# A change to a kernel

A Trainium2 kernel in Tile for eight cores. Each change is traced through the code before it is run; then its result is given, and at the end why.

## The inputs

From the reference program:

~~~python
D_MODEL = 1024
BATCH = 1
SEQ = 256
DEPTH = 1
DEC_BATCH = 1
DEC_SEQ = 1024
PAST_LEN = 128
MIX_WIDTH = D_MODEL
ATTN_WIDTH = MIX_WIDTH // 2
CONV_WIDTH = MIX_WIDTH - ATTN_WIDTH
HEAD_DIM = 64
N_HEADS = ATTN_WIDTH // HEAD_DIM
DILATED_BRANCHES = ((128, 1), (512, 4), (2048, 16))
CONV_KERNEL = 31
D_FF = 2816
FFN_RESIDUAL_WEIGHT = 0.5
IN_PROJ_WIDTH = 3 * ATTN_WIDTH + 2 * CONV_WIDTH
RMS_EPS = 1e-6
LN_EPS = 1e-5
NEG_INF = -1e30
kernel_name = "hymba_longnet_conformer_encoder"
_drawn_inputs = setup_float32
def setup_float32(seed: int = 0) -> dict:
    key = jax.random.key(0)
    ks = jax.random.split(key, 24)
    f32 = jnp.float32
    def nrm(k, shape, scale):
        return jax.random.normal(k, shape, f32) * scale
    def gain(k, n):
        return 1.0 + 0.1 * jax.random.normal(k, (DEPTH, n), f32)
    return {
        "x_prompt": jax.random.normal(ks[0], (BATCH, SEQ, D_MODEL), f32),
        "x_sample": jax.random.normal(ks[1], (DEC_BATCH, DEC_SEQ, D_MODEL), f32),
        "ffn1_pre_g": gain(ks[2], D_MODEL),
        "ffn1_w_gu": nrm(ks[3], (DEPTH, D_MODEL, 2 * D_FF), D_MODEL ** -0.5),
        "ffn1_w_down": nrm(ks[4], (DEPTH, D_FF, D_MODEL), D_FF ** -0.5),
        "ffn1_post_g": gain(ks[5], D_MODEL),
        "mix_pre_g": gain(ks[6], D_MODEL),
        "w_in": nrm(ks[7], (DEPTH, D_MODEL, IN_PROJ_WIDTH), D_MODEL ** -0.5),
        "conv_w": nrm(ks[8], (DEPTH, CONV_KERNEL, 1, CONV_WIDTH), CONV_KERNEL ** -0.5),
        "conv_b": nrm(ks[9], (DEPTH, CONV_WIDTH), 0.02),
        "conv_ln_g": gain(ks[10], CONV_WIDTH),
        "conv_ln_b": nrm(ks[11], (DEPTH, CONV_WIDTH), 0.02),
        "w_out": nrm(ks[12], (DEPTH, MIX_WIDTH, D_MODEL), MIX_WIDTH ** -0.5),
        "mix_post_g": gain(ks[13], D_MODEL),
        "ffn2_pre_g": gain(ks[14], D_MODEL),
        "ffn2_w_gu": nrm(ks[15], (DEPTH, D_MODEL, 2 * D_FF), D_MODEL ** -0.5),
        "ffn2_w_down": nrm(ks[16], (DEPTH, D_FF, D_MODEL), D_FF ** -0.5),
        "ffn2_post_g": gain(ks[17], D_MODEL),
        "final_g": gain(ks[18], D_MODEL),
    }
def setup_float32(seed=0):
    import zlib
    import numpy as np
    out = dict(_drawn_inputs(seed))
    spreads = {}
    factors = {'conv_ln_b': 4.369}
    for name, (base, spread) in spreads.items():
        noise = np.random.default_rng([zlib.crc32(name.encode()), seed]).standard_normal(out[name].shape)
        drawn = base * np.exp(spread * noise) if base else spread * noise
        out[name] = __import__('jax').numpy.asarray(drawn.astype(out[name].dtype))
    for name, factor in factors.items():
        out[name] = (out[name] * factor).astype(out[name].dtype)
    return out
def setup_inputs():
    return {k: jnp.asarray(v).astype(jnp.bfloat16) for k, v in setup_float32(0).items()}
~~~

## The kernel

This version passes the check below. Parts that the changes do not touch are left out, as marked.

~~~python
import numpy as np
import ml_dtypes
import concourse.bass as bass
from concourse import mybir
from concourse.replica_groups import PhysicalAddress, get_dma_mask_from_physical, logical_to_physical_core_id
BF = mybir.dt.bfloat16
F32 = mybir.dt.float32
AF = mybir.ActivationFunctionType
ALU = mybir.AluOpType
AX = mybir.AxisListType
T = 160
TS = 128
TP = 32
NH = 8
GROUP = [list(range(8))]
def input_shard_spec():
    c = ("core_a", "core_b")
    return {"x_prompt": (None, c, None), "x_sample": (None, c, None), "ffn1_w_down": (None, "hbm", None)}
def _tables():
    bf = ml_dtypes.bfloat16
    neg = -1e30
    dtab = np.full((8, 128, 768), neg, np.float32)
# ... lines 23 to 44 left out
    ident = np.eye(128, dtype=np.float32).astype(bf)
# ... lines 46 to 48 left out
    return tab.reshape(8 * 128, 1792), ident, psl
def kernel(tc, ins, outs):
    with tc.manual_schedule(engines={mybir.EngineType.PE, mybir.EngineType.Activation}):
        _body(tc, ins, outs)
def _body(tc, ins, outs):
# ... lines 54 to 58 left out
    vd = nc.dram_tensor("vd", (10 * 128, 512), BF)
    vpd = nc.dram_tensor("vpd", (256, 512), BF)
    with tc.sbuf_pool(name="const", bufs=1) as cp, tc.sbuf_pool(name="wring", bufs=7) as wp, \
            tc.sbuf_pool(name="act", bufs=1) as ap, tc.sbuf_pool(name="work", bufs=2) as kp, \
            tc.psum_pool(name="ps", bufs=6) as ps, tc.psum_pool(name="pst", bufs=2) as pst:
        def ptile(name):
            return ps.tile([128, 512], F32, name="p_" + name, tag="p")
        def stile(name):
            return pst.tile([128, 512], F32, name="s_" + name, tag="s")
        def wtile(name):
            return wp.tile([128, 4096], BF, name=name, tag="w")
        nc.scalar.preload_act_table_set("natural_log_exp_and_others")
        pid_s = nc.sync.partition_id()
        mem = nc.sync.snap(pid_s % 2)
        x_1 = ap.tile([128, 1024], BF, name="x_1", tag="xo")
        x_2 = ap.tile([128, 1024], BF, name="x_2", tag="xq")
        x_3 = ap.tile([64, 1024], BF, name="x_3", tag="xp")
        xs, xpr = ins["x_sample"][0], ins["x_prompt"][0]
        ident = cp.tile([128, 128], BF, name="ident")
        vrow = cp.tile([128, 128], BF, name="vrow")
        crow = cp.tile([128, 128], BF, name="crow")
        psl = cp.tile([128, 2], F32, name="psl")
# ... lines 81 to 90 left out
        off = {}
# ... lines 92 to 110 left out
        def load_gu(wn, j):
            src = ins[wn][0].rearrange("(k p) n -> p k n", p=128)
            w = 512 if j < 5 else 256
            res = []
            for half in range(2):
                tv = wtile(f"{wn}_{j}_{half}")[:, :8 * w].rearrange("p (k n) -> p k n", k=8)
                c0 = half * 2816 + j * 512
                for k in range(0, 8, 4):
                    nc.sync.dma_start(out=tv[:, k:k + 4, :], in_=src[:, k:k + 4, c0:c0 + w])
                res.append(tv)
            return res
        def load_rows(wn, k0, n, ncol, tv=None):
            src = ins[wn][0].rearrange("(k p) n -> p k n", p=128)
            if tv is None:
                tv = wtile(f"{wn}_{k0}")[:, :n * ncol].rearrange("p (k n) -> p k n", k=n)
            for k in range(0, n, 2):
                m = min(2, n - k)
                nc.sync.dma_start(out=tv[:, k:k + m, :], in_=src[:, k0 + k:k0 + k + m, :])
            return [tv[:, k, :] for k in range(n)]
        def load_cols(wn, width, order):
            src = ins[wn][0].rearrange("(k p) n -> p k n", p=128)
            tiles = {}
            for c in order:
                tv = wtile(f"{wn}_{c}")[:, :8 * width].rearrange("p (k n) -> p k n", k=8)
                nc.sync.dma_start(out=tv, in_=src[:, :, c * width:(c + 1) * width])
                tiles[c] = tv
            return tiles
# ... lines 138 to 140 left out
        cdh = [ap.tile([128, 2, 31, 128], BF, name=f"cdiag{i}", tag=f"g16{'ab'[i]}") for i in range(2)]
        cdiag = [cdh[c // 2][:, c % 2] for c in range(4)]
        ones = cp.tile([128, 128], BF, name="ones")
        nc.vector.memset(ones[:], 1.0)
        eps = cp.tile([128, 2], F32, name="eps")
        nc.vector.memset(eps[:, 0:1], 1e-6)
        nc.vector.memset(eps[:, 1:2], 1e-5)
        g1 = cp.tile([128, 8], F32, name="g1")
# ... lines 149 to 151 left out
        hT = ap.tile([128, 8, 2 * T], BF, name="hT", tag="hT")
        xT = ap.tile([128, 8, T], F32, name="xT")
        sq0 = ap.tile([128, 8, 2 * T], BF, name="sq0", tag="ysb")
# ... lines 155 to 163 left out
        def rstd_row(sq_ap, nch, n, scale, e, name, tag="rstd", bufs=2, width=T):
            pp = stile(name)
            for k in range(nch):
                nc.tensor.matmul(pp[:, :n], lhsT=ones[:], rhs=sq_ap[:, k, :], start=(k == 0), stop=(k == nch - 1))
            r = kp.tile([128, width], F32, name="rstd", tag=tag, bufs=bufs)
            nc.scalar.activation(r[:, :n], pp[:, :n], AF.Ln, scale=scale, bias=eps[:, e:e + 1])
            nc.scalar.activation(r[:, :n], r[:, :n], AF.Exp, scale=-0.5)
            return r[:, :n]
        def rstd_col(sq_ap, n, name):
            pp = stile(name)
            for k in range(8):
                nc.tensor.matmul(pp[:n, 0:1], lhsT=sq_ap[:, k, :], rhs=ones[:, 0:1], start=(k == 0), stop=(k == 7))
            r = kp.tile([128, 1], F32, name="rcol", tag="rcol", bufs=3)
            nc.scalar.activation(r[:n], pp[:n, 0:1], AF.Ln, scale=1.0 / 1024, bias=eps[:n, 0:1])
            nc.scalar.activation(r[:n], r[:n], AF.Exp, scale=-0.5)
            return r
        act = ap.tile([128, 11, 2 * T], BF, name="act1", tag="big8")
        def swiglu_act(g, u, r, out, n):
            sg = kp.tile([128, 384], F32, name="sg", tag="sg")
            su = kp.tile([128, 384], F32, name="su", tag="su")
            nc.vector.tensor_tensor(sg[:, :n], g, r, ALU.mult)
            nc.scalar.activation(sg[:, :n], sg[:, :n], AF.Silu)
            nc.vector.tensor_tensor(su[:, :n], u, r, ALU.mult)
            nc.gpsimd.tensor_tensor(out, sg[:, :n], su[:, :n], ALU.mult)
        def gu1_mm(i):
            j, c = divmod(i, 4)
            pp = [ptile("g"), ptile("u")]
            for half in range(2):
                for k in range(8):
                    nc.tensor.matmul(pp[half][:, :2 * T], lhsT=gu1[j, half][:, k, c * 128:(c + 1) * 128], rhs=hT[:, k, :],
                                     start=(k == 0), stop=(k == 7))
            return pp
        def gu1_act(i, pp):
            swiglu_act(pp[0][:, :2 * T], pp[1][:, :2 * T], r0, act[:, i, :], 2 * T)
        pp_0 = gu1_mm(0)
        r0 = rstd_row(sq0, 8, 2 * T, 1.0 / 1024, 0, "r0", tag="r0", bufs=1, width=2 * T)
        gu1_act(0, pp_0)
        gu1_act(1, gu1_mm(1))
        vecs = cp.tile([128, 72], F32, name="vecs")
        cw = cp.tile([128, 124], BF, name="cw")
        pv = stile("vec")
        nc.tensor.transpose(pv[:].bitcast(BF)[:, :nvr], vrow[:nvr, :], ident[:nvr, :nvr])
        nc.vector.tensor_copy(vecs[:, :nvr], pv[:].bitcast(BF)[:, :nvr])
        pv2 = stile("cw")
        nc.tensor.transpose(pv2[:].bitcast(BF)[:, :124], crow[:124, :], ident[:124, :124])
        nc.vector.tensor_copy(cw[:], pv2[:].bitcast(BF)[:, :124])
        for hf in range(2):
            pt = stile("xr")
            pb = pt[:].bitcast(BF)
            for k in range(4):
# ... lines 214 to 216 left out
            nc.scalar.copy(xT[:, hf * 4:hf * 4 + 4, :], pb[:, :4 * T].rearrange("p (k t) -> p k t", k=4))
        def vec(name, c):
            return vecs[:, off[name] + c:off[name] + c + 1]
        hpost = cp.tile([128, 16], F32, name="hpost")
        nc.vector.tensor_scalar(hpost[:, :8], vecs[:, off["ffn1_post_g"]:off["ffn1_post_g"] + 8], 0.5, None, ALU.mult)
        nc.vector.tensor_scalar(hpost[:, 8:], vecs[:, off["ffn2_post_g"]:off["ffn2_post_g"] + 8], 0.5, None, ALU.mult)
        qcl = ap.tile([128, 4, 2, 516], BF, name="qcl", tag="hT")
        qw = ap.tile([128, 4, 2, 128], BF, name="qw")
        qp = ap.tile([128, 4, 2, 128], BF, name="qp")
        kT = ap.tile([128, 10, 4, T], BF, name="kT", tag="gat_a")
        ed = ap.tile([128, 10, 4, 60], BF, name="ed", tag="ed")
        zt = ap.tile([128, 512], BF, name="zt", tag="vs")
        idsl = cp.tile([128, NH, 128], BF, name="idsl")
        idp = cp.tile([128, 2, 128], BF, name="idp")
# ... lines 231 to 242 left out
        btab = cp.tile([128, 1792], BF, name="btab")
        nc.sync.dma_start(out=btab[:], in_=tab_d[bass.ds(pid_s * 128, 128), :])
        win = load_cols("w_in", 512, [4, 3, 1, 2, 0])
        for i in range(2, 11):
            gu1_act(i, gu1_mm(i))
            if i < 10:
                c, hf = divmod(i - 2, 2)
                t0, t1 = (0, 16) if hf == 0 else (16, 31)
                (nc.vector, nc.gpsimd)[hf].tensor_tensor(cdiag[c][:, t0:t1, :], ident[:].unsqueeze(1).to_broadcast([128, t1 - t0, 128]),
                                                         cw[:, t0 * 4 + c:t1 * 4:4].unsqueeze(2).to_broadcast([128, t1 - t0, 128]), ALU.mult)
        wout = load_rows("w_out", 0, 4, 1024) + load_rows("w_out", 4, 4, 1024)
        nc.scalar.preload_act_table_set("natural_log_exp_and_others")
        y_sb = ap.tile([128, 8, T], F32, name="y_sb", tag="ysb")
        def bc(r, m, n):
            return r.unsqueeze(1).to_broadcast([128, m, n])
        def both(out, a, b, op, split=5):
            nc.vector.tensor_tensor(out[:, :split, :], a[:, :split, :], b[:, :split, :], op)
            nc.gpsimd.tensor_tensor(out[:, split:, :], a[:, split:, :], b[:, split:, :], op)
        def gvec(name, n):
            return vecs[:, off[name]:off[name] + 8].unsqueeze(2).to_broadcast([128, 8, n])
        class Norm:
            def __init__(self, c0, n, gpost, gpre, hout, add=None):
                self.c0, self.n, self.gpre, self.hout, self.add = c0, n, gpre, hout, add
                self.cs = slice(c0, c0 + n)
                self.gp = gpost.unsqueeze(2).to_broadcast([128, 8, n])
                self.sq = kp.tile([128, 8, 128], BF, name="sqb", tag="sqb")[:, :, :n]
                self.yv = y_sb[:, :, self.cs]
            def evac(self, bank, o0, no):
                bv = bank[:, :no * self.n].rearrange("p (o t) -> p o t", o=no)
                os = slice(o0, o0 + no)
                if self.add is None:
                    nc.scalar.activation(self.sq[:, os, :], bv, AF.Square)
                    nc.vector.tensor_tensor(self.yv[:, os, :], bv, self.gp[:, os, :], ALU.mult)
                else:
                    nc.vector.tensor_tensor(self.yv[:, os, :], bv, self.add[:, os, :], ALU.add)
                    nc.scalar.activation(self.sq[:, os, :], self.yv[:, os, :], AF.Square)
                    nc.gpsimd.tensor_tensor(self.yv[:, os, :], self.yv[:, os, :], self.gp[:, os, :], ALU.mult)
            def st1(self):
                n, yv, xv = self.n, self.yv, xT[:, :, self.cs]
                r = bc(rstd_row(self.sq, 8, n, 1.0 / 1024, 0, "post"), 8, n)
                both(yv, yv, r, ALU.mult)
                both(xv, xv, yv, ALU.add)
                both(self.hout[:, :, self.cs], xv, gvec(self.gpre, n), ALU.mult)
                nc.scalar.activation(self.sq, xv, AF.Square)
            def row(self):
                self.r = rstd_row(self.sq, 8, self.n, 1.0 / 1024, 0, "pre", tag="rpre")
                return self.r
            def col(self):
                self.rc = rstd_col(self.sq, self.n, "prec")
                return self.rc
        def down(wk, srck, c0, n, o0, no, bank=None, ks=None, first=True, last=True):
            bank = bank or ptile("dn")
            ks = ks or range(len(wk))
            for o in range(no):
                for i, k in enumerate(ks):
                    nc.tensor.matmul(bank[:, o * n:(o + 1) * n], lhsT=wk[k][:, (o0 + o) * 128:(o0 + o + 1) * 128], rhs=srck(k)[:, c0:c0 + n],
                                     start=(first and i == 0 and (last or o == 0)), stop=(last and i == len(ks) - 1 and (first or o == no - 1)))
            return bank
        ysend_t = ap.tile([128, 8 * T], BF, name="ysend", tag="sqbuf")
        yr_t = ap.tile([128, 8 * T], BF, name="yr", tag="yr")
        def yblk(t, blk):
            return t[:, 8 * blk[0]:8 * (blk[0] + blk[1])].rearrange("p (o t) -> p o t", o=8)
        h2 = ap.tile([128, 8, T], BF, name="h2", tag="h")
        k_own = ap.tile([128, 4, T], BF, name="k_own")
        q_sb = ap.tile([128, 4, T], BF, name="q_sb")
        v_s = ap.tile([128, 512], BF, name="v_s", tag="vs")
        v_p = ap.tile([32, 512], BF, name="v_p")
        e_own = ap.tile([128, 4, 60], BF, name="e_own")
        glu_s = ap.tile([128, 4, 128], BF, name="glu_s")
        glu_b = ap.tile([128, 4, 5, 62], BF, name="glu_b")
        actk = lambda k: act[:, k, :]
        BA, BB = (0, 96), (96, 64)
        def peer(blk, b):
            c0, n = blk
            bank = down(dn1, actk, T + c0, n, 4 * b, 4)
            bv = bank[:, :4 * n].rearrange("p (o t) -> p o t", o=4)
            nc.scalar.copy(yblk(ysend_t, blk)[:, 4 * b:4 * b + 4, :], bv)
        def send(cc, si, blk):
            c0, n = blk
            for arm in tc.SwitchCoreId([mybir.EngineType.Pool], n=128):
                dst = logical_to_physical_core_id(arm.logical ^ 1)
                pa = PhysicalAddress.from_phys(dst)
                cc.remote_dma(yr_t[:, 8 * c0:8 * (c0 + n)], ysend_t[:, 8 * c0:8 * (c0 + n)], remote_sem=cc.sems[si], pid=pa.pnc, routing_id=pa.rid,
                              dma_engine_mask=get_dma_mask_from_physical(int(arm), dst))
            cc.wait_inc(cc.sems[si], 16, acquire=[yr_t[:, 8 * c0:8 * (c0 + n)]])
        def proj(wt, dst, blk):
            c0, n = blk
            for c in range(4):
                for k in range(8):
                    nc.tensor.matmul(dst[:, c * n:(c + 1) * n], lhsT=wt[:, k, c * 128:(c + 1) * 128], rhs=h2[:, k, c0:c0 + n],
                                     start=(k == 0), stop=(k == 7))
        def c4(t, n):
            return t[:, :4 * n].rearrange("p (c t) -> p c t", c=4)
        def sigmoid_tail(e):
            nc.vector.tensor_scalar(e, e, 1e37, 1.0, ALU.min, ALU.add)
            nc.scalar.activation(e, e, AF.Ln)
            nc.scalar.activation(e, e, AF.Exp, scale=-1.0)
        def gate_b(blk, r):
            n = blk[1]
            pb = ptile("gb")
            proj(win[4], pb, blk)
            eg = kp.tile([128, 384], F32, name="eg", tag="sg")
            nc.vector.tensor_tensor(c4(eg, n), c4(pb, n), bc(r, 4, n), ALU.mult)
            nc.scalar.activation(eg[:, :4 * n], eg[:, :4 * n], AF.Exp, scale=-1.0)
            sigmoid_tail(eg[:, :4 * n])
            return eg
        def gate_a(blk, r, eg, segs):
            n = blk[1]
            pa = ptile("ga")
            proj(win[3], pa, blk)
            ta = kp.tile([128, 384], F32, name="ta", tag="su")
            nc.vector.tensor_tensor(c4(ta, n), c4(pa, n), bc(r, 4, n), ALU.mult)
            for dst, a, b in segs:
                nc.vector.tensor_tensor(dst, c4(eg, n)[:, :, a:b], c4(ta, n)[:, :, a:b], ALU.mult)
        def keys(blk, r):
            c0, n = blk
            pk = ptile("k")
            proj(win[1], pk, blk)
            nc.vector.tensor_tensor(k_own[:, :, c0:c0 + n], c4(pk, n), bc(r, 4, n), ALU.mult)
        def queries(blk, r):
            c0, n = blk
            pq = ptile("q")
            proj(win[0], pq, blk)
            nc.vector.scalar_tensor_tensor(q_sb[:, :, c0:c0 + n], c4(pq, n), 0.125, bc(r, 4, n), ALU.mult, ALU.mult)
        def values(blk):
            c0, n = blk
            pv = ptile("v")
            for k in range(8):
                nc.tensor.matmul(pv[:n, :], lhsT=h2[:, k, c0:c0 + n], rhs=win[2][:, k, :], start=(k == 0), stop=(k == 7))
            return pv
        with tc.collective(replica_groups=GROUP, alternate_barrier_sems=True, shared_outs=[yr_t[:]], sems=2) as cc:
# ... lines 374 to 376 left out
            nA = Norm(*BA, hpost[:, 0:8], "mix_pre_g", h2, add=yblk(yr_t, BA))
            oa0 = down(dn1, actk, *BA, 0, 4)
            oa1 = down(dn1, actk, *BA, 4, 4)
            peer(BB, 0)
            nA.evac(oa0, 0, 4)
            nA.evac(oa1, 4, 4)
            peer(BB, 1)
            send(cc, 1, BB)
        nA.st1()
        nB = Norm(*BB, hpost[:, 0:8], "mix_pre_g", h2, add=yblk(yr_t, BB))
        ob0 = down(dn1, actk, *BB, 0, 4)
        ob1 = down(dn1, actk, *BB, 4, 4)
        rA = nA.row()
        cA = nA.col()
        nB.evac(ob0, 0, 4)
        nB.evac(ob1, 4, 4)
        egA = gate_b(BA, rA)
        nB.st1()
        gate_a(BA, rA, egA, [(glu_s[:, :, 0:96], 0, 96)])
        keys(BA, rA)
        rB = nB.row()
        cB = nB.col()
        pvA = values(BA)
        nc.scalar.activation(v_s[0:96, :], pvA[0:96, :], AF.Copy, scale=cA[0:96])
        nc.gpsimd.tensor_copy(e_own[:, :, 0:15], glu_s[:, :, 0:15])
        nc.gpsimd.tensor_copy(glu_b[:, :, 0, 15:62], glu_s[:, :, 0:47])
        nc.gpsimd.tensor_copy(glu_b[:, :, 1, :], glu_s[:, :, 17:79])
        egB = gate_b(BB, rB)
        gate_a(BB, rB, egB, [(glu_s[:, :, 96:128], 0, 32), (glu_b[:, :, 4, 15:47], 32, 64)])
        nc.vector.tensor_copy(e_own[:, :, 15:30], glu_s[:, :, 113:128])
        nc.vector.tensor_copy(e_own[:, :, 30:45], glu_b[:, :, 4, 15:30])
        nc.vector.tensor_copy(e_own[:, :, 45:60], glu_b[:, :, 4, 32:47])
        keys(BB, rB)
        pvB = values(BB)
        nc.scalar.activation(v_s[96:128, :], pvB[0:32, :], AF.Copy, scale=cB[0:32])
        nc.scalar.activation(v_p[:], pvB[32:64, :], AF.Copy, scale=cB[32:64])
        nc.vector.tensor_copy(glu_b[:, :, 2, :], glu_s[:, :, 49:111])
        nc.vector.tensor_copy(glu_b[:, :, 3, 0:47], glu_s[:, :, 81:128])
        vdm = vd[128:9 * 128, :]
        with tc.collective(replica_groups=GROUP, shared_outs=[kT[:, 1:9], vdm, vpd[:, :], ed[:, 1:9]], sems=4) as cc:
# ... lines 417 to 421 left out
            i3 = cc.remote_dma_broadcast_einops(vpd[:, :], v_p[:], remote_sem=cc.sems[2], repeat="R p f -> S (R p) f")
            cc.wait_inc(cc.sems[3], i4, acquire=[ed[:, 1:9]])
            cc.wait_inc(cc.sems[0], i1, acquire=[kT[:, 1:9]])
            cc.wait_inc(cc.sems[1], i2, acquire=[vdm])
            cc.wait_inc(cc.sems[2], i3, acquire=[vpd[:, :]])
        queries(BA, rA)
        queries(BB, rB)
        for c in range(4):
            for hf in range(2):
                rs = slice(64 * hf, 64 * hf + 64)
                nc.gpsimd.tensor_copy(qcl[rs, c, hf, :].rearrange("p (c k) -> p c k", k=129)[:, :, 0:128:4],
                                      q_sb[rs, c, :TS].rearrange("p (n c) -> p c n", c=4))
                nc.vector.tensor_copy(qw[rs, c, hf, :], q_sb[rs, c, :TS])
                hh = 2 * c + hf
                nc.vector.tensor_copy(qp[rs, c, hf, 32 * (hh % 4):32 * (hh % 4) + 32], q_sb[rs, c, TS:])
# ... lines 437 to 443 left out
        nc.vector.tensor_copy(glu_b[:, :, 4, 0:15], ed[:, bass.ds(pid_v, 1), :, 45:60].squeeze(1))
        nc.vector.tensor_copy(glu_b[:, :, 4, 47:62], ed[:, bass.ds(pid_v + 2, 1), :, 30:45].squeeze(1))
        kwin = ap.tile([128, 4, 128], BF, name="kwin")
        nc.vector.tensor_copy(kwin[:, :, 0:64], kT[:, bass.ds(pid_v + 2, 1), :, 0:64].squeeze(1))
        nc.vector.tensor_copy(kwin[:, :, 64:128], kT[:, bass.ds(pid_v, 1), :, 64:128].squeeze(1))
        vwin = ap.tile([128, 512], BF, name="vwin")
        vcl = ap.tile([128, 2, 4, 512], BF, name="vcl", tag="big8")
        vpt = ap.tile([128, 2, 512], BF, name="vpt", tag="xp")
# ... lines 452 to 455 left out
        oT = ap.tile([128, 4, T], BF, name="oT")
        c_sb = ap.tile([128, 4, T], F32, name="c_sb", tag="ed")
        c_bf = ap.tile([128, 4, T], BF, name="c_bf", tag="yr")
        def softmax(S, n):
            nm = kp.tile([128, 1], F32, name="nm", tag="nm", bufs=4)
            den = kp.tile([128, 1], F32, name="den", tag="den", bufs=4)
            nc.vector.tensor_reduce(nm[:], S[:, :n], AX.X, ALU.max, negate=True)
            P = kp.tile([128, 512], BF, name="P", tag="P", bufs=4)
            nc.scalar.activation(P[:, :n], S[:, :n], AF.Exp, bias=nm[:], accum_out=den[:])
            nc.vector.reciprocal(den[:], den[:])
            dg = kp.tile([128, 128], BF, name="dg", tag="dg", bufs=4)
            nc.vector.tensor_scalar(dg[:], ident[:], den[:], None, ALU.mult)
            return P, dg, n
        def transp(Pn):
            P, dg, n = Pn
            pt = ptile("pt")
            for b in range(n // 128):
                nc.tensor.matmul(pt[:, b * 128:(b + 1) * 128], lhsT=P[:, b * 128:(b + 1) * 128], rhs=dg[:], start=True, stop=True)
            PT = kp.tile([128, 512], BF, name="PT", tag="PT", bufs=7)
            nc.scalar.copy(PT[:, :n // 2], pt[:, :n // 2])
            nc.vector.tensor_copy(PT[:, n // 2:n], pt[:, n // 2:n])
            return PT
        def s_head(h):
            ch, hf = divmod(h, 2)
            S = ptile("S")
            nc.tensor.matmul(S[:], lhsT=idsl[:, h, :], rhs=btab[:, 0:512], start=True, stop=False)
            nc.tensor.matmul(S[:, 256:512], lhsT=ident[:], rhs=btab[:, 768:1024], start=False, stop=False)
            nc.tensor.matmul(S[:, 256:512], lhsT=ident[:], rhs=btab[:, 1280:1536], start=False, stop=False)
            nc.tensor.matmul(S[:, 0:128], lhsT=qw[:, ch, hf, :], rhs=k_own[:, ch, :TS], start=False, stop=False)
            nc.tensor.matmul(S[:, 128:256], lhsT=qw[:, ch, hf, :], rhs=kwin[:, ch, :], start=False, stop=False)
            for c in range(4):
                nc.tensor.matmul(S[:, 256:512].rearrange("p (r n) -> p r n", n=32), lhsT=qcl[:, ch, hf, c * 128:(c + 1) * 128],
                                 rhs=kT[:, 1:9, ch, c:128:4], start=False, stop=(c == 3))
            return softmax(S, 512)
        def s_prompt(t):
            S = ptile("Sp")
            nc.tensor.matmul(S[:, :256], lhsT=idp[:, t, :], rhs=btab[:, 512:768], start=True, stop=False)
            nc.tensor.matmul(S[:, :256], lhsT=ident[:], rhs=btab[:, 1024:1280], start=False, stop=False)
            nc.tensor.matmul(S[:, :256], lhsT=ident[:], rhs=btab[:, 1536:1792], start=False, stop=False)
            for g in range(4):
                h = 4 * t + g
                nc.tensor.matmul(S[:, :256].rearrange("p (r n) -> p r n", n=32), lhsT=qp[:, h // 2, h % 2, :],
                                 rhs=kT[:, 1:9, h // 2, TS:], start=False, stop=(g == 3))
            return softmax(S, 256)
        def pv_head(h, PT):
            ch, hf = divmod(h, 2)
            cs = slice(ch * 128, ch * 128 + 128)
            O = stile("O")
            nc.tensor.matmul(O[:, :TS], lhsT=v_s[:, cs], rhs=PT[:, 0:128], start=True, stop=False)
            nc.tensor.matmul(O[:, :TS], lhsT=vwin[:, cs], rhs=PT[:, 128:256], start=False, stop=False)
            for b in range(2):
                for c in range(4):
                    nc.tensor.matmul(O[:, c:TS:4], lhsT=vcl[:, b, c, cs], rhs=PT[:, 256 + 128 * b + c:384 + 128 * b:4],
                                     start=False, stop=(b == 1 and c == 3))
            rs = slice(64 * hf, 64 * hf + 64)
            nc.vector.tensor_copy(oT[rs, ch, :TS], O[rs, :TS])
        def pv_prompt(t, PT):
            O = stile("Op")
            for g in range(4):
                h = 4 * t + g
                for b in range(2):
                    nc.tensor.matmul(O[:, g * 32:(g + 1) * 32], lhsT=vpt[:, b, (h // 2) * 128:(h // 2 + 1) * 128],
                                     rhs=PT[:, b * 128 + g * 32:b * 128 + (g + 1) * 32], start=(b == 0), stop=(b == 1))
            for hf in range(2):
                rs = slice(64 * hf, 64 * hf + 64)
                nc.vector.tensor_copy(oT[rs, 2 * t:2 * t + 2, TS:], O[rs, :128].rearrange("p (a b i) -> p a b i", b=2, i=32)[:, :, hf, :])
        def conv(c):
            pc = ptile("cv")
            for t in range(31):
                nc.tensor.matmul(pc[:, :T].rearrange("p (b n) -> p b n", n=32), lhsT=cdiag[c][:, t, :], rhs=glu_b[:, c, :, t:t + 32],
                                 start=(t == 0), stop=(t == 30))
            nc.scalar.activation(c_sb[:, c, :], pc[:, :T], AF.Identity, bias=vec("conv_b", c))
            nc.vector.tensor_scalar(c_bf[:, c, :], pc[:, :T], vec("conv_b", c), None, ALU.add)
        def ln_mean():
            pm = stile("mu")
            for k in range(4):
                nc.tensor.matmul(pm[:, :T], lhsT=ones[:], rhs=c_bf[:, k, :], start=(k == 0), stop=(k == 3))
            mu = kp.tile([128, T], F32, name="mu", tag="rstd")
            nc.scalar.mul(mu[:], pm[:, :T], 1.0 / 512)
            nc.vector.tensor_tensor(c_sb[:], c_sb[:], bc(mu[:], 4, T), ALU.subtract)
            nc.scalar.activation(c_bf[:], c_sb[:], AF.Square)
        cT = ap.tile([128, 4, T], BF, name="cT")
        def ln_var():
            r = rstd_row(c_bf, 4, T, 1.0 / 512, 1, "ln")
            nc.vector.tensor_tensor(c_sb[:], c_sb[:], bc(r, 4, T), ALU.mult)
            for c in range(4):
                nc.gpsimd.tensor_scalar(c_sb[:, c, :], c_sb[:, c, :], vec("conv_ln_g", c), vec("conv_ln_b", c), ALU.mult, ALU.add)
            ce = ap.tile([128, 4, T], F32, name="ce", tag="sqbuf")
            nc.scalar.activation(ce[:], c_sb[:], AF.Exp, scale=-1.0)
            sigmoid_tail(ce[:])
            nc.vector.tensor_tensor(cT[:], c_sb[:], ce[:], ALU.mult)
        P, PT = {}, {}
        def do(seq):
            for item in seq.split():
                kind, i = item[0], int(item[1:])
                if kind == "c":
                    conv(i)
                elif kind == "s":
                    P[i] = s_head(i) if i < 8 else s_prompt(i - 8)
                elif kind == "t":
                    PT[i] = transp(P[i])
                elif kind == "v":
                    pv_head(i, PT[i]) if i < 8 else pv_prompt(i - 8, PT[i])
                elif kind == "m":
                    ln_mean()
                else:
                    ln_var()
        msrc = lambda k: oT[:, k, :] if k < 4 else cT[:, k - 4, :]
        gm = vecs[:, off["mix_post_g"]:off["mix_post_g"] + 8]
        h3 = ap.tile([128, 8, T], BF, name="h3", tag="h")
        SA, SB = (0, 128), (128, 32)
        do("c0 c1 s0 c2 s1 s2 c3 s3 t0 m0 s4 t1 s5 t2 r0 s6 t3 s7 t4 v0 t5 v1 t6 v2 t7")
        dh = [ap.tile([128, 8, 1024], BF, name=f"dn2_{i}", tag=f"g16{'ab'[i]}") for i in range(2)]
        dn2 = load_rows("ffn2_w_down", 0, 8, 1024, dh[0]) + load_rows("ffn2_w_down", 8, 8, 1024, dh[1])
# ... lines 570 to 575 left out
        do("v3 s8 v4 v5 s9 v6 v7")
        nA = Norm(*SA, gm, "ffn2_pre_g", h3)
# ... lines 578 to 581 left out
        do("t8 t9")
        nA.st1()
        do("v8 v9")
        nB = Norm(*SB, gm, "ffn2_pre_g", h3)
        wb = down(wout, msrc, *SB, 0, 8)
        nB.evac(wb, 0, 8)
        rA = nA.row()
        nB.st1()
        act2 = ap.tile([128, 22, T], BF, name="act2", tag="big8")
        r2 = kp.tile([128, T], F32, name="r2", tag="r2", bufs=1)
        def gu2_mm(i, c0, n):
            j, c = divmod(i, 4)
            pp = ptile("gu")
            for half in range(2):
                for k in range(8):
                    nc.tensor.matmul(pp[:, half * n:(half + 1) * n], lhsT=gu2[j, half][:, k, c * 128:(c + 1) * 128],
                                     rhs=h3[:, k, c0:c0 + n], start=(k == 0), stop=(k == 7))
            return pp
        def gu2_act(i, c0, n, pp):
            swiglu_act(pp[:, :n], pp[:, n:2 * n], r2[:, c0:c0 + n], act2[:, i, c0:c0 + n], n)
        nc.vector.tensor_copy(r2[:, :128], rA)
        pA = [gu2_mm(i, *SA) for i in range(3)]
        rB = nB.row()
        nc.vector.tensor_copy(r2[:, 128:], rB)
# ... lines 606 to 612 left out
        oF = ap.tile([128, 8, T], BF, name="oF", tag="h")
        all_a = ap.tile([96, 8, 1024], BF, name="all_a", tag="gat_a")
        all_b = ap.tile([64, 8, 1024], BF, name="all_b", tag="hT")
        o_a = ap.tile([96, 1024], BF, name="o_a", tag="xo")
        o_b = ap.tile([64, 1024], BF, name="o_b", tag="xq")
        act2k = lambda k: act2[:, k, :]
        g2p = hpost[:, 8:16]
        def emit(blk, dst, rc):
            c0, n = blk
            pt = stile("ot")
            pb = pt[:].bitcast(BF)
            for k in range(8):
                nc.tensor.transpose(pb[:n, k * 128:(k + 1) * 128], oF[:, k, c0:c0 + n], ident[:])
            nc.scalar.activation(dst[:, :512], pb[:n, :512], AF.Copy, scale=rc[:n])
            nc.vector.tensor_scalar(dst[:, 512:], pb[:n, 512:], rc[:n], None, ALU.mult)
        nA = Norm(*BA, g2p, "final_g", oF)
        for b in range(2):
            nA.evac(down(dn2, act2k, *BA, 4 * b, 4), 4 * b, 4)
        nB = Norm(*BB, g2p, "final_g", oF)
        b0 = down(dn2, act2k, *BB, 0, 4)
        nA.st1()
        nB.evac(b0, 0, 4)
        b1 = down(dn2, act2k, *BB, 4, 4)
        nB.evac(b1, 4, 4)
        emit(BA, o_a, nA.col())
        nB.st1()
        emit(BB, o_b, nB.col())
        with tc.collective(replica_groups=GROUP, shared_outs=[all_a[:], all_b[:]], sems=2) as cc:
            for i, (dst, src) in enumerate(((all_a, o_a), (all_b, o_b))):
                inc = cc.remote_dma_broadcast_einops(dst[:], src[:], remote_sem=cc.sems[i], repeat="R p f -> S p R f")
                cc.wait_inc(cc.sems[i], inc, acquire=[dst[:]])
        osv = outs[1][0].rearrange("(r p) f -> p r f", p=128)
        nc.sync.dma_start(out=osv[0:96], in_=all_a[:])
        nc.sync.dma_start(out=osv[96:128], in_=all_b[0:32])
        nc.scalar.dma_start(out=outs[0][0].rearrange("(r p) f -> p r f", p=32), in_=all_b[32:64])
~~~

## The check

Each version is built for the chip and then run in the instruction-level simulator with its race detector on. The run must end, and the outputs must be finite and agree with the reference within bounds. A version can fail by a data race, a semaphore race, a deadlock, NaN or inf, wrong values, a read of memory that it has not written, or a refusal by the build. The simulator fills memory that was never written with NaN and refuses most reads of bytes that still belong to an earlier tile. Tile gives a tile its slot at its first write; tiles of one tag take their slots in the order in which the code first writes them, while other ready work may be reordered; a deadlock over slots is found when the kernel is built.

## Change 1, to the kernel above

~~~diff
--- before.py
+++ after.py
@@ -75,8 +75,8 @@
         x_3 = ap.tile([64, 1024], BF, name="x_3", tag="xp")
         xs, xpr = ins["x_sample"][0], ins["x_prompt"][0]
         ident = cp.tile([128, 128], BF, name="ident")
-        vrow = cp.tile([128, 128], BF, name="vrow")
-        crow = cp.tile([128, 128], BF, name="crow")
+        vrow = ap.tile([128, 128], BF, name="vrow", tag="vwin")
+        crow = ap.tile([128, 128], BF, name="crow", tag="kwin")
         psl = cp.tile([128, 2], F32, name="psl")
         nc.sync.dma_start(out=x_1[:], in_=xs[bass.ds(mem * 128, 128), :])
         nc.sync.dma_start(out=x_2[32:128, :], in_=xs[bass.ds(128 - mem * 128, 96), :])
@@ -184,7 +184,7 @@
             nc.vector.tensor_tensor(sg[:, :n], g, r, ALU.mult)
             nc.scalar.activation(sg[:, :n], sg[:, :n], AF.Silu)
             nc.vector.tensor_tensor(su[:, :n], u, r, ALU.mult)
-            nc.gpsimd.tensor_tensor(out, sg[:, :n], su[:, :n], ALU.mult)
+            nc.vector.tensor_tensor(out, sg[:, :n], su[:, :n], ALU.mult)
         def gu1_mm(i):
             j, c = divmod(i, 4)
             pp = [ptile("g"), ptile("u")]
@@ -201,12 +201,14 @@
         gu1_act(1, gu1_mm(1))
         vecs = cp.tile([128, 72], F32, name="vecs")
         cw = cp.tile([128, 124], BF, name="cw")
+        cwf = cp.tile([128, 124], F32, name="cwf")
         pv = stile("vec")
         nc.tensor.transpose(pv[:].bitcast(BF)[:, :nvr], vrow[:nvr, :], ident[:nvr, :nvr])
         nc.vector.tensor_copy(vecs[:, :nvr], pv[:].bitcast(BF)[:, :nvr])
         pv2 = stile("cw")
         nc.tensor.transpose(pv2[:].bitcast(BF)[:, :124], crow[:124, :], ident[:124, :124])
         nc.vector.tensor_copy(cw[:], pv2[:].bitcast(BF)[:, :124])
+        nc.vector.tensor_copy(cwf[:], cw[:])
         for hf in range(2):
             pt = stile("xr")
             pb = pt[:].bitcast(BF)
@@ -247,9 +249,11 @@
             gu1_act(i, gu1_mm(i))
             if i < 10:
                 c, hf = divmod(i - 2, 2)
-                t0, t1 = (0, 16) if hf == 0 else (16, 31)
-                (nc.vector, nc.gpsimd)[hf].tensor_tensor(cdiag[c][:, t0:t1, :], ident[:].unsqueeze(1).to_broadcast([128, t1 - t0, 128]),
-                                                         cw[:, t0 * 4 + c:t1 * 4:4].unsqueeze(2).to_broadcast([128, t1 - t0, 128]), ALU.mult)
+                if hf == 0:
+                    nc.gpsimd.tensor_tensor(cdiag[c][:, 0:14, :], ident[:].unsqueeze(1).to_broadcast([128, 14, 128]),
+                                            cw[:, c:56:4].unsqueeze(2).to_broadcast([128, 14, 128]), ALU.mult)
+                for t in range(14 + 9 * hf, 23 + 8 * hf):
+                    nc.scalar.activation(cdiag[c][:, t, :], ident[:], AF.Copy, scale=cwf[:, t * 4 + c:t * 4 + c + 1])
         wout = load_rows("w_out", 0, 4, 1024) + load_rows("w_out", 4, 4, 1024)
         nc.scalar.preload_act_table_set("natural_log_exp_and_others")
         y_sb = ap.tile([128, 8, T], F32, name="y_sb", tag="ysb")
@@ -290,12 +294,12 @@
             def col(self):
                 self.rc = rstd_col(self.sq, self.n, "prec")
                 return self.rc
-        def down(wk, srck, c0, n, o0, no, bank=None, ks=None, first=True, last=True):
+        def down(wk, srck, c0, n, o0, no, bank=None, ks=None, first=True, last=True, at=0):
             bank = bank or ptile("dn")
             ks = ks or range(len(wk))
             for o in range(no):
                 for i, k in enumerate(ks):
-                    nc.tensor.matmul(bank[:, o * n:(o + 1) * n], lhsT=wk[k][:, (o0 + o) * 128:(o0 + o + 1) * 128], rhs=srck(k)[:, c0:c0 + n],
+                    nc.tensor.matmul(bank[:, (at + o) * n:(at + o + 1) * n], lhsT=wk[k][:, (o0 + o) * 128:(o0 + o + 1) * 128], rhs=srck(k)[:, c0:c0 + n],
                                      start=(first and i == 0 and (last or o == 0)), stop=(last and i == len(ks) - 1 and (first or o == no - 1)))
             return bank
         ysend_t = ap.tile([128, 8 * T], BF, name="ysend", tag="sqbuf")
@@ -341,6 +345,7 @@
             n = blk[1]
             pb = ptile("gb")
             proj(win[4], pb, blk)
+            r = r() if callable(r) else r
             eg = kp.tile([128, 384], F32, name="eg", tag="sg")
             nc.vector.tensor_tensor(c4(eg, n), c4(pb, n), bc(r, 4, n), ALU.mult)
             nc.scalar.activation(eg[:, :4 * n], eg[:, :4 * n], AF.Exp, scale=-1.0)
@@ -376,40 +381,39 @@
             send(cc, 0, BA)
             nA = Norm(*BA, hpost[:, 0:8], "mix_pre_g", h2, add=yblk(yr_t, BA))
             oa0 = down(dn1, actk, *BA, 0, 4)
+            nA.evac(oa0, 0, 4)
             oa1 = down(dn1, actk, *BA, 4, 4)
+            nA.evac(oa1, 4, 4)
             peer(BB, 0)
-            nA.evac(oa0, 0, 4)
-            nA.evac(oa1, 4, 4)
             peer(BB, 1)
             send(cc, 1, BB)
         nA.st1()
         nB = Norm(*BB, hpost[:, 0:8], "mix_pre_g", h2, add=yblk(yr_t, BB))
         ob0 = down(dn1, actk, *BB, 0, 4)
+        nB.evac(ob0, 0, 4)
         ob1 = down(dn1, actk, *BB, 4, 4)
         rA = nA.row()
-        cA = nA.col()
-        nB.evac(ob0, 0, 4)
         nB.evac(ob1, 4, 4)
         egA = gate_b(BA, rA)
         nB.st1()
         gate_a(BA, rA, egA, [(glu_s[:, :, 0:96], 0, 96)])
         keys(BA, rA)
-        rB = nB.row()
+        egB = gate_b(BB, lambda: nB.row())
+        gate_a(BB, nB.r, egB, [(glu_s[:, :, 96:128], 0, 32), (glu_b[:, :, 4, 15:47], 32, 64)])
+        nc.vector.tensor_copy(e_own[:, :, 0:15], glu_s[:, :, 0:15])
+        nc.vector.tensor_copy(e_own[:, :, 15:30], glu_s[:, :, 113:128])
+        nc.vector.tensor_copy(e_own[:, :, 30:45], glu_b[:, :, 4, 15:30])
+        nc.vector.tensor_copy(e_own[:, :, 45:60], glu_b[:, :, 4, 32:47])
+        keys(BB, nB.r)
+        cA = nA.col()
         cB = nB.col()
         pvA = values(BA)
         nc.scalar.activation(v_s[0:96, :], pvA[0:96, :], AF.Copy, scale=cA[0:96])
-        nc.gpsimd.tensor_copy(e_own[:, :, 0:15], glu_s[:, :, 0:15])
-        nc.gpsimd.tensor_copy(glu_b[:, :, 0, 15:62], glu_s[:, :, 0:47])
-        nc.gpsimd.tensor_copy(glu_b[:, :, 1, :], glu_s[:, :, 17:79])
-        egB = gate_b(BB, rB)
-        gate_a(BB, rB, egB, [(glu_s[:, :, 96:128], 0, 32), (glu_b[:, :, 4, 15:47], 32, 64)])
-        nc.vector.tensor_copy(e_own[:, :, 15:30], glu_s[:, :, 113:128])
-        nc.vector.tensor_copy(e_own[:, :, 30:45], glu_b[:, :, 4, 15:30])
-        nc.vector.tensor_copy(e_own[:, :, 45:60], glu_b[:, :, 4, 32:47])
-        keys(BB, rB)
         pvB = values(BB)
         nc.scalar.activation(v_s[96:128, :], pvB[0:32, :], AF.Copy, scale=cB[0:32])
         nc.scalar.activation(v_p[:], pvB[32:64, :], AF.Copy, scale=cB[32:64])
+        nc.vector.tensor_copy(glu_b[:, :, 0, 15:62], glu_s[:, :, 0:47])
+        nc.vector.tensor_copy(glu_b[:, :, 1, :], glu_s[:, :, 17:79])
         nc.vector.tensor_copy(glu_b[:, :, 2, :], glu_s[:, :, 49:111])
         nc.vector.tensor_copy(glu_b[:, :, 3, 0:47], glu_s[:, :, 81:128])
         vdm = vd[128:9 * 128, :]
@@ -425,15 +429,16 @@
             cc.wait_inc(cc.sems[1], i2, acquire=[vdm])
             cc.wait_inc(cc.sems[2], i3, acquire=[vpd[:, :]])
         queries(BA, rA)
-        queries(BB, rB)
-        for c in range(4):
-            for hf in range(2):
-                rs = slice(64 * hf, 64 * hf + 64)
-                nc.gpsimd.tensor_copy(qcl[rs, c, hf, :].rearrange("p (c k) -> p c k", k=129)[:, :, 0:128:4],
-                                      q_sb[rs, c, :TS].rearrange("p (n c) -> p c n", c=4))
-                nc.vector.tensor_copy(qw[rs, c, hf, :], q_sb[rs, c, :TS])
-                hh = 2 * c + hf
-                nc.vector.tensor_copy(qp[rs, c, hf, 32 * (hh % 4):32 * (hh % 4) + 32], q_sb[rs, c, TS:])
+        queries(BB, nB.r)
+        for hf in range(2):
+            rs = slice(64 * hf, 64 * hf + 64)
+            nc.vector.tensor_copy(qw[rs, :, hf, :], q_sb[rs, :, :TS])
+            for c in range(4):
+                nc.scalar.copy(qcl[rs, c, hf, :].rearrange("p (c k) -> p c k", k=129)[:, :, 0:128:4],
+                               q_sb[rs, c, :TS].rearrange("p (n c) -> p c n", c=4))
+            for c2 in range(2):
+                o = 64 * c2 + 32 * hf
+                nc.vector.tensor_copy(qp[rs, c2::2, hf, o:o + 32], q_sb[rs, c2::2, TS:])
         gu2 = {}
         for j in range(3):
             gu2[j, 0], gu2[j, 1] = load_gu("ffn2_w_gu", j)
@@ -443,10 +448,10 @@
         nc.vector.tensor_copy(glu_b[:, :, 3, 47:62], ed[:, bass.ds(pid_v + 2, 1), :, 0:15].squeeze(1))
         nc.vector.tensor_copy(glu_b[:, :, 4, 0:15], ed[:, bass.ds(pid_v, 1), :, 45:60].squeeze(1))
         nc.vector.tensor_copy(glu_b[:, :, 4, 47:62], ed[:, bass.ds(pid_v + 2, 1), :, 30:45].squeeze(1))
-        kwin = ap.tile([128, 4, 128], BF, name="kwin")
+        kwin = ap.tile([128, 4, 128], BF, name="kwin", tag="kwin")
         nc.vector.tensor_copy(kwin[:, :, 0:64], kT[:, bass.ds(pid_v + 2, 1), :, 0:64].squeeze(1))
         nc.vector.tensor_copy(kwin[:, :, 64:128], kT[:, bass.ds(pid_v, 1), :, 64:128].squeeze(1))
-        vwin = ap.tile([128, 512], BF, name="vwin")
+        vwin = ap.tile([128, 512], BF, name="vwin", tag="vwin")
         vcl = ap.tile([128, 2, 4, 512], BF, name="vcl", tag="big8")
         vpt = ap.tile([128, 2, 512], BF, name="vpt", tag="xp")
         nc.gpsimd.dma_start(out=vcl[:], in_=vdm.rearrange("(b n c) d -> n b c d", b=2, c=4))
@@ -466,14 +471,16 @@
             dg = kp.tile([128, 128], BF, name="dg", tag="dg", bufs=4)
             nc.vector.tensor_scalar(dg[:], ident[:], den[:], None, ALU.mult)
             return P, dg, n
-        def transp(Pn):
+        def transp(Pn, h):
             P, dg, n = Pn
             pt = ptile("pt")
             for b in range(n // 128):
                 nc.tensor.matmul(pt[:, b * 128:(b + 1) * 128], lhsT=P[:, b * 128:(b + 1) * 128], rhs=dg[:], start=True, stop=True)
             PT = kp.tile([128, 512], BF, name="PT", tag="PT", bufs=7)
-            nc.scalar.copy(PT[:, :n // 2], pt[:, :n // 2])
-            nc.vector.tensor_copy(PT[:, n // 2:n], pt[:, n // 2:n])
+            if n == 512 and h % 8 in (1, 4, 6):
+                nc.vector.tensor_copy(PT[:, :n], pt[:, :n])
+            else:
+                nc.scalar.copy(PT[:, :n], pt[:, :n])
             return PT
         def s_head(h):
             ch, hf = divmod(h, 2)
@@ -525,7 +532,7 @@
                 nc.tensor.matmul(pc[:, :T].rearrange("p (b n) -> p b n", n=32), lhsT=cdiag[c][:, t, :], rhs=glu_b[:, c, :, t:t + 32],
                                  start=(t == 0), stop=(t == 30))
             nc.scalar.activation(c_sb[:, c, :], pc[:, :T], AF.Identity, bias=vec("conv_b", c))
-            nc.vector.tensor_scalar(c_bf[:, c, :], pc[:, :T], vec("conv_b", c), None, ALU.add)
+            nc.gpsimd.tensor_copy(c_bf[:, c, :], c_sb[:, c, :])
         def ln_mean():
             pm = stile("mu")
             for k in range(4):
@@ -535,13 +542,18 @@
             nc.vector.tensor_tensor(c_sb[:], c_sb[:], bc(mu[:], 4, T), ALU.subtract)
             nc.scalar.activation(c_bf[:], c_sb[:], AF.Square)
         cT = ap.tile([128, 4, T], BF, name="cT")
+        ngb = cp.tile([128, 8], F32, name="ngb")
+        for i, nm in enumerate(("conv_ln_g", "conv_ln_b")):
+            nc.gpsimd.tensor_scalar(ngb[:, 4 * i:4 * i + 4], vecs[:, off[nm]:off[nm] + 4], -1.0, 1.0, ALU.mult, ALU.mult)
+        ce = ap.tile([128, 4, T], F32, name="ce", tag="sqbuf")
         def ln_var():
             r = rstd_row(c_bf, 4, T, 1.0 / 512, 1, "ln")
             nc.vector.tensor_tensor(c_sb[:], c_sb[:], bc(r, 4, T), ALU.mult)
+        def ln_exp():
             for c in range(4):
+                nc.scalar.activation(ce[:, c, :], c_sb[:, c, :], AF.Exp, scale=ngb[:, c:c + 1], bias=ngb[:, 4 + c:5 + c])
                 nc.gpsimd.tensor_scalar(c_sb[:, c, :], c_sb[:, c, :], vec("conv_ln_g", c), vec("conv_ln_b", c), ALU.mult, ALU.add)
-            ce = ap.tile([128, 4, T], F32, name="ce", tag="sqbuf")
-            nc.scalar.activation(ce[:], c_sb[:], AF.Exp, scale=-1.0)
+        def ln_silu():
             sigmoid_tail(ce[:])
             nc.vector.tensor_tensor(cT[:], c_sb[:], ce[:], ALU.mult)
         P, PT = {}, {}
@@ -553,18 +565,22 @@
                 elif kind == "s":
                     P[i] = s_head(i) if i < 8 else s_prompt(i - 8)
                 elif kind == "t":
-                    PT[i] = transp(P[i])
+                    PT[i] = transp(P[i], i)
                 elif kind == "v":
                     pv_head(i, PT[i]) if i < 8 else pv_prompt(i - 8, PT[i])
                 elif kind == "m":
                     ln_mean()
+                elif kind == "r":
+                    ln_var()
+                elif kind == "g":
+                    ln_exp()
                 else:
-                    ln_var()
+                    ln_silu()
         msrc = lambda k: oT[:, k, :] if k < 4 else cT[:, k - 4, :]
         gm = vecs[:, off["mix_post_g"]:off["mix_post_g"] + 8]
         h3 = ap.tile([128, 8, T], BF, name="h3", tag="h")
         SA, SB = (0, 128), (128, 32)
-        do("c0 c1 s0 c2 s1 s2 c3 s3 t0 m0 s4 t1 s5 t2 r0 s6 t3 s7 t4 v0 t5 v1 t6 v2 t7")
+        do("c0 c1 c2 s0 c3 s1 m0 s2 t0 s3 r0 t1 s4 t2 g0 s5 v0 t3 s6 v1 t4 h0 s7 v2 t5 s8 v3 t6 s9 v4 t7")
         dh = [ap.tile([128, 8, 1024], BF, name=f"dn2_{i}", tag=f"g16{'ab'[i]}") for i in range(2)]
         dn2 = load_rows("ffn2_w_down", 0, 8, 1024, dh[0]) + load_rows("ffn2_w_down", 8, 8, 1024, dh[1])
         for j in range(3, 6):
@@ -573,20 +589,17 @@
         conv_ks, attn_ks = range(4, 8), range(4)
         wa0 = down(wout, msrc, *SA, 0, 4, ks=conv_ks, last=False)
         wa1 = down(wout, msrc, *SA, 4, 4, ks=conv_ks, last=False)
-        do("v3 s8 v4 v5 s9 v6 v7")
+        do("v5 t8 v6 t9 v7")
         nA = Norm(*SA, gm, "ffn2_pre_g", h3)
         down(wout, msrc, *SA, 0, 4, bank=wa0, ks=attn_ks, first=False)
         nA.evac(wa0, 0, 4)
         down(wout, msrc, *SA, 4, 4, bank=wa1, ks=attn_ks, first=False)
         nA.evac(wa1, 4, 4)
-        do("t8 t9")
-        nA.st1()
         do("v8 v9")
         nB = Norm(*SB, gm, "ffn2_pre_g", h3)
+        nA.st1()
         wb = down(wout, msrc, *SB, 0, 8)
         nB.evac(wb, 0, 8)
-        rA = nA.row()
-        nB.st1()
         act2 = ap.tile([128, 22, T], BF, name="act2", tag="big8")
         r2 = kp.tile([128, T], F32, name="r2", tag="r2", bufs=1)
         def gu2_mm(i, c0, n):
@@ -599,10 +612,11 @@
             return pp
         def gu2_act(i, c0, n, pp):
             swiglu_act(pp[:, :n], pp[:, n:2 * n], r2[:, c0:c0 + n], act2[:, i, c0:c0 + n], n)
-        nc.vector.tensor_copy(r2[:, :128], rA)
-        pA = [gu2_mm(i, *SA) for i in range(3)]
-        rB = nB.row()
-        nc.vector.tensor_copy(r2[:, 128:], rB)
+        pA = [gu2_mm(i, *SA) for i in range(2)]
+        nc.vector.tensor_copy(r2[:, :128], nA.row())
+        nB.st1()
+        pA.append(gu2_mm(2, *SA))
+        nc.vector.tensor_copy(r2[:, 128:], nB.row())
         for i in range(3):
             gu2_act(i, *SA, pA[i])
         for i in range(3):
@@ -619,28 +633,41 @@
         g2p = hpost[:, 8:16]
         def emit(blk, dst, rc):
             c0, n = blk
-            pt = stile("ot")
-            pb = pt[:].bitcast(BF)
-            for k in range(8):
-                nc.tensor.transpose(pb[:n, k * 128:(k + 1) * 128], oF[:, k, c0:c0 + n], ident[:])
-            nc.scalar.activation(dst[:, :512], pb[:n, :512], AF.Copy, scale=rc[:n])
-            nc.vector.tensor_scalar(dst[:, 512:], pb[:n, 512:], rc[:n], None, ALU.mult)
-        nA = Norm(*BA, g2p, "final_g", oF)
-        for b in range(2):
-            nA.evac(down(dn2, act2k, *BA, 4 * b, 4), 4 * b, 4)
-        nB = Norm(*BB, g2p, "final_g", oF)
-        b0 = down(dn2, act2k, *BB, 0, 4)
-        nA.st1()
-        nB.evac(b0, 0, 4)
-        b1 = down(dn2, act2k, *BB, 4, 4)
-        nB.evac(b1, 4, 4)
-        emit(BA, o_a, nA.col())
-        nB.st1()
-        emit(BB, o_b, nB.col())
-        with tc.collective(replica_groups=GROUP, shared_outs=[all_a[:], all_b[:]], sems=2) as cc:
-            for i, (dst, src) in enumerate(((all_a, o_a), (all_b, o_b))):
-                inc = cc.remote_dma_broadcast_einops(dst[:], src[:], remote_sem=cc.sems[i], repeat="R p f -> S p R f")
-                cc.wait_inc(cc.sems[i], inc, acquire=[dst[:]])
+            for half in range(2):
+                pt = stile("ot")
+                pb = pt[:].bitcast(BF)
+                for k in range(4):
+                    nc.tensor.transpose(pb[:n, k * 128:(k + 1) * 128], oF[:, 4 * half + k, c0:c0 + n], ident[:])
+                if half == 0:
+                    nc.scalar.activation(dst[:, :512], pb[:n, :512], AF.Copy, scale=rc[:n])
+                else:
+                    nc.vector.tensor_scalar(dst[:, 512:], pb[:n, :512], rc[:n], None, ALU.mult)
+        def send0(cc, si, dst, src):
+            for arm in tc.SwitchCoreId([mybir.EngineType.Pool], n=128):
+                rank = arm.logical % 8
+                root = logical_to_physical_core_id(arm.logical - rank)
+                pa = PhysicalAddress.from_phys(root)
+                cc.remote_dma(dst[:, rank, :], src[:], remote_sem=cc.sems[si], pid=pa.pnc, routing_id=pa.rid,
+                              dma_engine_mask=get_dma_mask_from_physical(int(arm), root))
+                if rank == 0:
+                    total = sum(bin(get_dma_mask_from_physical(logical_to_physical_core_id(arm.logical + r), root)).count("1") for r in range(8))
+                    cc.wait_inc(cc.sems[si], total, acquire=[dst[:]])
+        with tc.collective(replica_groups=GROUP, alternate_barrier_sems=True, shared_outs=[all_a[:], all_b[:]], sems=2) as cc:
+            nA = Norm(*BA, g2p, "final_g", oF)
+            for b in range(2):
+                nA.evac(down(dn2, act2k, *BA, 4 * b, 4), 4 * b, 4)
+            nB = Norm(*BB, g2p, "final_g", oF)
+            b0 = down(dn2, act2k, *BB, 0, 2)
+            nA.st1()
+            down(dn2, act2k, *BB, 2, 2, bank=b0, at=2)
+            nB.evac(b0, 0, 4)
+            b1 = down(dn2, act2k, *BB, 4, 4)
+            nB.evac(b1, 4, 4)
+            emit(BA, o_a, nA.col())
+            send0(cc, 0, all_a, o_a)
+            nB.st1()
+            emit(BB, o_b, nB.col())
+            send0(cc, 1, all_b, o_b)
         osv = outs[1][0].rearrange("(r p) f -> p r f", p=128)
         nc.sync.dma_start(out=osv[0:96], in_=all_a[:])
         nc.sync.dma_start(out=osv[96:128], in_=all_b[0:32])
~~~

### Trace

1. Hunks in order.
 - `vrow` and `crow` move from pool `cp` to `ap`, under tags `vwin` and `kwin`.
 - `swiglu_act` does its last product on VectorE.
 - `cwf`, an F32 copy of `cw`, is added.
 - `cdiag` is built by GpSimd (taps 0 to 13) and ScalarE (the rest).
 - `down` gains `at`. `gate_b` accepts a callable `r`.
 - In the first collective, `nA.evac` moves before `peer(BB, ...)`.
 - `rB`, `cA` and `cB` move, and the halo copies move to VectorE after the gates.
 - The `qw`, `qp` and `qcl` copies are regrouped. `transp` uses one engine per tile.
 - `c_bf` is copied from `c_sb` by GpSimd. LayerNorm is split into `ln_var`, `ln_exp` and `ln_silu`, with `ngb`.
 - The attention order string is new. Norm rows around `gu2_mm` move.
 - `emit` uses two banks. The last collective opens earlier and gathers to rank 0 through `send0`.

2. Tags. `crow` is [128,128] BF, 256 bytes per partition, and `kwin` is 1024 bytes; `vrow` and `vwin` are the same pair of sizes. The last readers of `crow` and `vrow` are the two transposes before the `xr` loop. `kwin` and `vwin` are first written after the second collective, so each slot is free by then. `cwf` and `ngb` add 544 bytes to `cp`, padding included, which loses 512, so space barely moves.

3. `cdiag`. With `hf=0`, GpSimd writes taps 0:14 and the loop is `range(14, 23)`. With `hf=1` it is `range(23, 31)`. Together that is 0 to 30 exactly. `cw[:, c:56:4]` gives t*4+c for 14 values, and the ScalarE scale is `cwf[:, t*4+c]`, a [128,1] F32 pointer. The last trip, i=9, has c=3, hf=1, t=30, column 123 of 124. `cwf` is written right after `cw`. Whether ScalarE could wait here for an earlier holder of `g16a`/`g16b` depends on left-out lines. The printed users are only `cdh` and the later `dn2_i`, so no holder appears.

4. First collective. ScalarE and PE run in code order. Does ScalarE block in `nA.evac`, whose Square needs the peer's block, before its own BB copies? The data needed is BA, and `send(cc, 0, BA)` stands before `nA.evac` on both cores. Neither core needs the other's BB to finish BA, so no cycle forms. The reads of `oa0` and `oa1` stand before `peer(BB, 0)` in the code, inside six slots.

5. Moved reads of the norms. `egB = gate_b(BB, lambda: nB.row())` calls `row` after `proj`, and `row` sets `self.r`. The next call reads `nB.r` as an argument, so it exists. `nA.col()` now comes much later; it reads `nA.sq`. Tag `sqb` has two buffers, held by `nA` and `nB`; the third Norm first writes only after `v7`, so `nA.sq` is intact. `rcol` has three buffers and two live tiles.

6. Halo copies. `e_own[..., 0:15]` reads `glu_s` 0:15, from `gate_a(BA)`. 113:128 and `glu_b` 4, 15:47 come from the BB segments. All are written before, and `e_own` is complete before the collective. `glu_b` row 0 is filled before its halo, and row 1 is filled whole. The order of VectorE operations is under Tile's dependences.

7. Queries. `o = 64*c2 + 32*hf` against the old `32*((2c+hf) % 4)`: c=0, hf=1 gives 32 both ways; c=3, hf=1 gives 96 both ways (c2=1, slice `1::2` holds 1 and 3). `qcl` keeps its index c*129+4n and only the engine changes; ScalarE may read and write SBUF.

8. Slots in the new order. `P`, `dg`, `nm`, `den` have four. After `s3` the live ones are 0 to 3 with `t0` already issued; `s4` follows `t1`, and `s9` follows `t6` with 7 and 8 live, so three at most remain. `PT` has seven: after `t7` the live ones are 5, 6, 7. In the `do` strings every PSUM tile of tag `p` is read soon after its allocation; `wa0` and `wa1` are held across the two tiles of `t8` and `t9`: four of six. Tag `s` tiles are each read by the code just after. Does PE ever wait for a release that stands later? At `pA`, two banks, then `nA.row()`, `nB.st1()` on tag `s`, then the third bank; the consumers follow. No.

9. LayerNorm. `ngb` holds -g and -b, so `Exp(scale*x + bias)` is exp(-(g*x+b)), the old argument. It reads `c_sb` before GpSimd rewrites that chunk, a tracked write after read. `do` maps `r`, `g` and the remaining letter `h` correctly, in the order r0, g0, h0, before `wa0` reads `cT`. `c_bf` is copied from `c_sb`, SBUF to SBUF, so GpSimd touches no PSUM. `ce` under `sqbuf` is first written at g0, after `ysend` was sent.

10. `down` with `at=2`, n=64: columns 128 to 255 of `b0`, after columns 0 to 127 are finished groups. The Trainium skill's PSUM page says a first matmul clears bits over the bank and not data, so finished sums stay. `emit` fills 512 BF columns per bank, half 1 taking k=4..7 into `dst[:, 512:]`. ScalarE and VectorE now read different banks there, as they do in `transp`.

11. Last collective. `dst[:, rank, :]` on the root is [96,1024], matching `o_a`; ranks 0 to 7 fill all eight columns. The root waits for the sum of popcounts of the eight masks, on one semaphore per block, so blocks A and B cannot fill each other's count. The wait asks for the whole total, consistent with the rule on the Trainium skill's DMA page that only the full increment means landed. The earlier `send` waits 16 with the same kind of mask; whether popcount equals the increment for every distance rests on the builder. Nothing a non-root core does needs the root after the entry barrier, and the root's Pool wait stands before only its own later work. No cycle.

12. Alternate barrier semaphores appear in the first and third collectives; the second, over the same group, separates them. `gat_a` and `hT` held `kT` and `qcl`, last read in attention, before the entry, so a remote write does not meet a reader.

13. What do cores 1 to 7 read in `nc.sync.dma_start(out=osv[0:96], in_=all_a[:])`? Nothing is sent to their `all_a`. The tile is 16384 bytes per partition over `kT`'s 12800, so the DMA copies old or unwritten bytes into those cores' own `outs`. On rank 0 all bytes have landed first. The fault is met only if the check reads outputs of the other ranks or the simulator refuses this copy there. Tile sees the tile as a declared `shared_outs`. The printed lines do not say which core's output is compared.

14. Weighing. Arithmetic, slots, orders and indices close. The riskiest new access is the read of `all_a` on non-root cores; on the root it is closed by `cc.wait_inc(cc.sems[si], total, acquire=[dst[:]])`. The gather, with its root computed as `arm.logical - rank`, fits a result taken from rank 0. The forecast is a pass, with a refused or NaN read on other ranks as the main alternative.

Verdict before the run: it passes the check (chance of passing: 63 in 100).

### Result

The version read memory that it had not written, or went out of bounds.

~~~text
concourse.bass_interp.WorkerFailure: Worker process crashed during simulation: 6 (exit code 1), 7 (exit code 1)
Worker 6 raised RuntimeError: Attempt to read data for sbuf tensor all_a_3122 (id: 235) accessed memory that's potentially conflicting with
- kT_324 (line 228, id: 43)
(The other workers' errors are in this exception's `raised`, and on stderr.)
~~~

## Trying a fix

Step 13 found this fault. Workers 6 and 7 are not the root, so `all_a_3122` gets no bytes there, and its store reads what still belongs to `kT_324`. `all_b` has the same slip. Every core stores `outs`, so each needs the gathered rows; a guarded store leaves seven cores' outputs unwritten.

~~~diff
--- before.py
+++ after.py
@@ -644,13 +644,6 @@
                     nc.vector.tensor_scalar(dst[:, 512:], pb[:n, :512], rc[:n], None, ALU.mult)
         def send0(cc, si, dst, src):
-            for arm in tc.SwitchCoreId([mybir.EngineType.Pool], n=128):
-                rank = arm.logical % 8
-                root = logical_to_physical_core_id(arm.logical - rank)
-                pa = PhysicalAddress.from_phys(root)
-                cc.remote_dma(dst[:, rank, :], src[:], remote_sem=cc.sems[si], pid=pa.pnc, routing_id=pa.rid,
-                              dma_engine_mask=get_dma_mask_from_physical(int(arm), root))
-                if rank == 0:
-                    total = sum(bin(get_dma_mask_from_physical(logical_to_physical_core_id(arm.logical + r), root)).count("1") for r in range(8))
-                    cc.wait_inc(cc.sems[si], total, acquire=[dst[:]])
+            inc = cc.remote_dma_broadcast_einops(dst[:], src[:], remote_sem=cc.sems[si], repeat="R p f -> S p R f")
+            cc.wait_inc(cc.sems[si], inc, acquire=[dst[:]])
         with tc.collective(replica_groups=GROUP, alternate_barrier_sems=True, shared_outs=[all_a[:], all_b[:]], sems=2) as cc:
             nA = Norm(*BA, g2p, "final_g", oF)
~~~

Each core now receives all eight rows of both blocks, and its stores wait for the announced count, so no store meets bytes of `kT` or `qcl`. The collective still opens before the last projections, and both tiles stay in `shared_outs`. No slot or space total changes. The remaining risks are the broadcast beside `alternate_barrier_sems=True` and a wrong value or race elsewhere in the large change that the crash hid; a pass is likelier. Chance of passing: 80 in 100.

The patched version passed the check.

The run confirms that, with every core's `all_a` and `all_b` filled, the reads are accepted; it was not made on a chip. The patch cures the fault but gives up the gather to rank 0, keeping the earlier opening and the split `emit`. "each needs the gathered rows" is not shown: that holds only if outputs of cores 1 to 7 count. Otherwise the three stores could be guarded by core instead.

## Why change 1 failed

The check's text decides: it refuses most reads of bytes that still belong to an earlier tile, and `tag="gat_a"` puts `all_a` on `kT`'s slot. Before the change the broadcast filled that slot on every core ahead of the stores.

On a chip, cores 1 to 7 would store stale bytes in their `outs`. Whether that spoils the result depends on whether `outs` is per core or shared, which the printed code does not settle (not run).

The trace in hindsight. Step 13 went to the right lines, then left the question open: "The fault is met only if the check reads outputs of the other ranks or the simulator refuses this copy there." The check's text, printed above, says that it refuses most such reads, so which core's output is compared was beside the point. Step 13 also noted `shared_outs`, which declares the tile but writes nothing locally. Step 14 then ranked a certain refusal below a pass.

Step 11 is wrong in wording: "the root's Pool wait stands before only its own later work". `cc.wait_inc` executes nothing by default; later accesses to the `acquire=` buffers wait for the count. After the join that count is padded up on the cores whose arm announced nothing, so their reads go on although no data came. Its finding of no cycle stands, and more simply.

Step 8's "After `s3` the live ones are 0 to 3" is off by one: `t0` stands before `s3`, so 1 to 3 are live, which agrees with its bound of three.

To carry over. When a broadcast to all cores becomes a gather to one root, check every later read of the gathered tile on the cores that no longer receive anything: the tile's slot there still holds the previous tile of its tag, or bytes never written, so such a read needs a guard on the core id, or the bytes it reads must first be written on that core, by a send to it or locally.
